# Second gate's modulation weights: load moved from the top-k stage to the output-projection stage, with its buffers, semaphores and matmul spread

A Trainium2 kernel in raw Bass, reviewed for correctness before it was run.

## The reference

~~~python
import jax, jax.numpy as jnp
from jax import lax
import numpy as np
D_MODEL = 1024
BATCH = 1
SEQ = 2048
DEPTH = 1
CTX_LEN = 256
GRID_W = 64
CONV_WIDTH = 512
HGRN_WIDTH = 512
MIX_WIDTH = CONV_WIDTH + HGRN_WIDTH
HGRN_HEAD_DIM = 128
HGRN_HEADS = HGRN_WIDTH // HGRN_HEAD_DIM
CONV_K = 31
CONV_PAD = (CONV_K - 1) // 2
CHUNK = 64
N_EXPERTS = 16
EXPERT_FF = D_MODEL
CAPACITY_FACTOR = 2
N_MOD = 6
EPS = 1e-6
OFF_CONV_A = 0
OFF_CONV_B = OFF_CONV_A + CONV_WIDTH
OFF_Q = OFF_CONV_B + CONV_WIDTH
OFF_I = OFF_Q + HGRN_WIDTH
OFF_FF = OFF_I + HGRN_WIDTH
OFF_FB = OFF_FF + HGRN_WIDTH
OFF_G = OFF_FB + HGRN_WIDTH
IN_COLS = OFF_G + HGRN_WIDTH
kernel_name = 'hymba_conformer_hgrn2_ecmoe_dit'
def rmsnorm(x, g):
    xf = x.astype(jnp.float32)
    y = xf * lax.rsqrt(jnp.mean(xf * xf, axis=-1, keepdims=True) + EPS)
    return (y * g.astype(jnp.float32)).astype(x.dtype)
def layernorm(x, g, b):
    xf = x.astype(jnp.float32)
    mu = jnp.mean(xf, axis=-1, keepdims=True)
    xc = xf - mu
    y = xc * lax.rsqrt(jnp.mean(xc * xc, axis=-1, keepdims=True) + EPS)
    return (y * g.astype(jnp.float32) + b.astype(jnp.float32)).astype(x.dtype)
def modulation(cvec, w, b):
    m = jnp.einsum('bd,de->be', jax.nn.silu(cvec), w) + b
    return [t[:, None, :] for t in jnp.split(m, N_MOD, axis=-1)]
def modulate(h, shift, scale):
    return h * (1 + scale) + shift
def dwconv_seq(u, taps):
    ch = u.shape[-1]
    return lax.conv_general_dilated(u, taps[:, None, :], window_strides=(1,),
                                    padding=[(CONV_PAD, CONV_PAD)],
                                    dimension_numbers=('NWC', 'WIO', 'NWC'),
                                    feature_group_count=ch)
def dwconv_grid(u, taps):
    b, n, ch = u.shape
    rows = n // GRID_W
    g = u.reshape(b, rows, GRID_W, ch)
    half = ch // 2
    dn = ('NHWC', 'HWIO', 'NHWC')
    horiz = lax.conv_general_dilated(g[..., :half], taps[None, :, None, :half], (1, 1),
                                     [(0, 0), (CONV_PAD, CONV_PAD)], dimension_numbers=dn,
                                     feature_group_count=half)
    vert = lax.conv_general_dilated(g[..., half:], taps[:, None, None, half:], (1, 1),
                                    [(CONV_PAD, CONV_PAD), (0, 0)], dimension_numbers=dn,
                                    feature_group_count=ch - half)
    return jnp.concatenate([horiz, vert], axis=-1).reshape(b, n, ch)
def conv_module(proj, taps, bias, ln_g, ln_b, conv_fn):
    u = proj[..., OFF_CONV_A:OFF_CONV_B] * jax.nn.sigmoid(proj[..., OFF_CONV_B:OFF_Q])
    u = conv_fn(u, taps) + bias
    return jax.nn.silu(layernorm(u, ln_g, ln_b))
def split_heads(t):
    b, n, _ = t.shape
    return t.reshape(b, n, HGRN_HEADS, HGRN_HEAD_DIM).transpose(0, 2, 1, 3)
def merge_heads(t):
    b, h, n, d = t.shape
    return t.transpose(0, 2, 1, 3).reshape(b, n, h * d)
def forget_gate(f_logits, lb):
    f = lb + (1.0 - lb) * jax.nn.sigmoid(f_logits.astype(jnp.float32))
    return split_heads(jnp.log(f)), split_heads(1.0 - f)
def gla_scan(k, v, log_f, s0, q=None):
    def to_chunks(t):
        b, h, n, d = t.shape
        return t.reshape(b, h, n // CHUNK, CHUNK, d).transpose(2, 0, 1, 3, 4)
    causal = jnp.tril(jnp.ones((CHUNK, CHUNK), dtype=bool))
    def step(state, xs):
        if q is None:
            kc, vc, gc = xs
        else:
            qc, kc, vc, gc = xs
        b = jnp.cumsum(gc, axis=2)
        b_last = b[:, :, -1:, :]
        k_dec = kc * jnp.exp(b_last - b)
        new_state = (jnp.exp(b_last[:, :, 0, :, None]) * state
                     + jnp.einsum('bhck,bhcv->bhkv', k_dec, vc))
        if q is None:
            return new_state, None
        o_inter = jnp.einsum('bhtk,bhkv->bhtv', qc * jnp.exp(b), state)
        diff = b[:, :, :, None, :] - b[:, :, None, :, :]
        decay = jnp.exp(jnp.where(causal[:, :, None], diff, -jnp.inf))
        scores = jnp.einsum('bhtk,bhsk,bhtsk->bhts', qc, kc, decay)
        o = o_inter + jnp.einsum('bhts,bhsv->bhtv', scores, vc)
        return new_state, o
    inputs = (k, v, log_f) if q is None else (q, k, v, log_f)
    xs = tuple(to_chunks(t) for t in inputs)
    state, o = lax.scan(step, s0, xs)
    if q is None:
        return state, None
    nc, b, h, cl, dv = o.shape
    return state, o.transpose(1, 2, 0, 3, 4).reshape(b, h, nc * cl, dv)
def hgrn_bidir(p_i, p_ff, p_fb, lb_l, s0_f, s0_b, q=None):
    v = split_heads(p_i.astype(jnp.float32))
    logf_f, k_f = forget_gate(p_ff, lb_l[0])
    logf_b, k_b = forget_gate(p_fb, lb_l[1])
    rev = lambda t: t[:, :, ::-1]
    qh = None if q is None else split_heads(q.astype(jnp.float32))
    s_f, o_f = gla_scan(k_f, v, logf_f, s0_f, qh)
    s_b, o_b = gla_scan(rev(k_b), rev(v), rev(logf_b), s0_b, None if qh is None else rev(qh))
    if q is None:
        return None, s_f, s_b
    return o_f + rev(o_b), s_f, s_b
def hgrn_readout(o, g, norm_g):
    y = o * lax.rsqrt(jnp.mean(o * o, axis=-1, keepdims=True) + EPS)
    return merge_heads(y) * norm_g.astype(jnp.float32) * jax.nn.silu(g.astype(jnp.float32))
def token_mixer(h, p, lb_l, conv_fn, s0_f, s0_b):
    proj = jnp.einsum('bnd,dc->bnc', h, p['w_in'])
    conv_out = conv_module(proj, p['taps'], p['conv_bias'], p['ln_g'], p['ln_b'], conv_fn)
    o, s_f, s_b = hgrn_bidir(proj[..., OFF_I:OFF_FF], proj[..., OFF_FF:OFF_FB],
                             proj[..., OFF_FB:OFF_G], lb_l, s0_f, s0_b,
                             q=proj[..., OFF_Q:OFF_I])
    hg = hgrn_readout(o, proj[..., OFF_G:IN_COLS], p['hgrn_g']).astype(h.dtype)
    mixed = jnp.concatenate([conv_out.astype(h.dtype), hg], axis=-1)
    return jnp.einsum('bnc,cd->bnd', mixed, p['w_out']), s_f, s_b
def expert_choice_ffn(h, p):
    b, n, d = h.shape
    cap = CAPACITY_FACTOR * n // N_EXPERTS
    logits = jnp.einsum('bnd,de->bne', h, p['router']).astype(jnp.float32)
    probs = jax.nn.softmax(logits, axis=-1)
    gate, idx = lax.top_k(probs.transpose(0, 2, 1), cap)
    xs = jax.vmap(lambda hb, ib: hb[ib])(h, idx)
    hid = (jax.nn.silu(jnp.einsum('becd,edf->becf', xs, p['w_gate']))
           * jnp.einsum('becd,edf->becf', xs, p['w_up']))
    out = jnp.einsum('becf,efd->becd', hid, p['w_down']) * gate[..., None].astype(h.dtype)
    y = jax.vmap(lambda ob, ib: jnp.zeros((n, d), ob.dtype).at[ib.reshape(-1)].add(
        ob.reshape(-1, d)))(out, idx)
    return y.astype(h.dtype)
def setup_inputs(seed: int = 0) -> dict:
    key = jax.random.key(seed)
    ks = jax.random.split(key, 21)
    f32 = jnp.float32
    def nrm(k, shape, scale):
        return jax.random.normal(k, shape, f32) * scale
    return {
        'x': nrm(ks[0], (BATCH, SEQ, D_MODEL), 1.0),
        'c': nrm(ks[1], (BATCH, D_MODEL), 1.0),
        'ctx': nrm(ks[2], (BATCH, CTX_LEN, D_MODEL), 1.0),
        'c_ctx': nrm(ks[3], (D_MODEL,), 1.0),
        'ada_w': nrm(ks[4], (DEPTH, D_MODEL, N_MOD * D_MODEL), D_MODEL ** -0.5),
        'ada_b': nrm(ks[5], (DEPTH, N_MOD * D_MODEL), 0.02),
        'norm1_g': 1.0 + nrm(ks[6], (DEPTH, D_MODEL), 0.02),
        'w_in': nrm(ks[7], (DEPTH, D_MODEL, IN_COLS), D_MODEL ** -0.5),
        'conv_taps': nrm(ks[8], (DEPTH, CONV_K, CONV_WIDTH), CONV_K ** -0.5),
        'conv_bias': nrm(ks[9], (DEPTH, CONV_WIDTH), 0.02),
        'conv_ln_g': 1.0 + nrm(ks[10], (DEPTH, CONV_WIDTH), 0.02),
        'conv_ln_b': nrm(ks[11], (DEPTH, CONV_WIDTH), 0.02),
        'hgrn_lb_logits': nrm(ks[12], (DEPTH + 1, 2, HGRN_WIDTH), 0.5),
        'hgrn_norm_g': 1.0 + nrm(ks[13], (DEPTH, HGRN_WIDTH), 0.02),
        'w_out': nrm(ks[14], (DEPTH, MIX_WIDTH, D_MODEL), MIX_WIDTH ** -0.5),
        'norm2_g': 1.0 + nrm(ks[15], (DEPTH, D_MODEL), 0.02),
        'router_w': nrm(ks[16], (DEPTH, D_MODEL, N_EXPERTS), D_MODEL ** -0.5),
        'w_gate': nrm(ks[17], (DEPTH, N_EXPERTS, D_MODEL, EXPERT_FF), D_MODEL ** -0.5),
        'w_up': nrm(ks[18], (DEPTH, N_EXPERTS, D_MODEL, EXPERT_FF), D_MODEL ** -0.5),
        'w_down': nrm(ks[19], (DEPTH, N_EXPERTS, EXPERT_FF, D_MODEL), EXPERT_FF ** -0.5),
        'final_g': 1.0 + nrm(ks[20], (D_MODEL,), 0.02),
    }
def reference(x, c, ctx, c_ctx, ada_w, ada_b, norm1_g, w_in, conv_taps, conv_bias,
              conv_ln_g, conv_ln_b, hgrn_lb_logits, hgrn_norm_g, w_out, norm2_g,
              router_w, w_gate, w_up, w_down, final_g):
    lower_bounds = jnp.cumsum(jax.nn.softmax(hgrn_lb_logits.astype(jnp.float32), axis=0),
                              axis=0)[:DEPTH]
    bsz = x.shape[0]
    zero_state = jnp.zeros((bsz, HGRN_HEADS, HGRN_HEAD_DIM, HGRN_HEAD_DIM), jnp.float32)
    for l in range(DEPTH):
        p = {'w_in': w_in[l], 'taps': conv_taps[l], 'conv_bias': conv_bias[l],
             'ln_g': conv_ln_g[l], 'ln_b': conv_ln_b[l], 'hgrn_g': hgrn_norm_g[l],
             'w_out': w_out[l], 'router': router_w[l], 'w_gate': w_gate[l],
             'w_up': w_up[l], 'w_down': w_down[l]}
        sh1, sc1, g1, sh2, sc2, g2 = modulation(c, ada_w[l], ada_b[l])
        csh1, csc1, cg1, csh2, csc2, cg2 = modulation(c_ctx[None, :], ada_w[l], ada_b[l])
        h_ctx = modulate(rmsnorm(ctx, norm1_g[l]), csh1, csc1)
        if l == DEPTH - 1:
            p_ctx = jnp.einsum('bnd,dc->bnc', h_ctx, w_in[l][:, OFF_I:OFF_G])
            _, s_f, s_b = hgrn_bidir(p_ctx[..., :HGRN_WIDTH],
                                     p_ctx[..., HGRN_WIDTH:2 * HGRN_WIDTH],
                                     p_ctx[..., 2 * HGRN_WIDTH:], lower_bounds[l],
                                     zero_state, zero_state)
        else:
            mix_ctx, s_f, s_b = token_mixer(h_ctx, p, lower_bounds[l], dwconv_seq,
                                            zero_state, zero_state)
            ctx = ctx + cg1 * mix_ctx
            ctx = ctx + cg2 * expert_choice_ffn(modulate(rmsnorm(ctx, norm2_g[l]), csh2, csc2), p)
        h = modulate(rmsnorm(x, norm1_g[l]), sh1, sc1)
        mix, _, _ = token_mixer(h, p, lower_bounds[l], dwconv_grid, s_f, s_b)
        x = x + g1 * mix
        x = x + g2 * expert_choice_ffn(modulate(rmsnorm(x, norm2_g[l]), sh2, sc2), p)
    return rmsnorm(x, final_g)
_drawn_inputs = setup_inputs
def setup_inputs(seed=0):
    import zlib
    import numpy as np
    out = dict(_drawn_inputs(seed))
    spreads = {}
    factors = {'ctx': 6.908,
     'c_ctx': 5.569,
     'norm1_g': 2.703,
     'conv_bias': 16.882,
     'conv_ln_g': 34.736,
     'conv_ln_b': 38.463,
     'hgrn_norm_g': 13.742,
     'final_g': 8.747,
     'norm2_g': 8.0}
    for name, (base, spread) in spreads.items():
        noise = np.random.default_rng([zlib.crc32(name.encode()), seed]).standard_normal(out[name].shape)
        drawn = base * np.exp(spread * noise) if base else spread * noise
        out[name] = __import__('jax').numpy.asarray(drawn.astype(out[name].dtype))
    for name, factor in factors.items():
        out[name] = (out[name] * factor).astype(out[name].dtype)
    return out
~~~

## The kernel before

This version passed the check below.

Parts that the change does not touch are left out, as marked.

~~~python
from contextlib import ExitStack
import concourse.bass as bass
from concourse import mybir
F32 = mybir.dt.float32
BF16 = mybir.dt.bfloat16
I32 = mybir.dt.int32
U32 = mybir.dt.uint32
ACT = mybir.ActivationFunctionType
ALU = mybir.AluOpType
AX = mybir.AxisListType
P = 128
D = 1024
KD = D // P
T = 2048
TC = 256
NT = T // P
SEG = 512
NSEG = T // SEG
CW = 512
NCT = CW // P
HEADS = 4
TAPS = 31
PAD = (TAPS - 1) // 2
GW = 64
GH = T // GW
CH = 32
NE = 16
CAP = 2 * T // NE
EPS = 1e-6
COL_A, COL_B, COL_Q, COL_I, COL_FF, COL_FB, COL_G = [512 * j for j in range(7)]
ROWW = D + NE
NOT_A_SLOT = 1000.0
class Mem:
    def __init__(self, nc, ctx, side=None):
        self.nc, self.ctx, self.side = nc, ctx, side
    def sb(self, name, shape, dt=F32):
        return self.ctx.enter_context(self.nc.sbuf_tensor(name, shape, dt, side=self.side))
    def ps(self, name, shape, dt=F32):
        return self.ctx.enter_context(self.nc.psum_tensor(name, shape, dt))
    def sem(self, name):
        return self.nc.alloc_semaphore(name)
    def sems(self, name, n):
        return [self.sem(f"{name}{i}") for i in range(n)]
def wait(engine, sem, value):
# ... lines 45 to 57 left out
def modulate_stage(nc, K, I, scr, CW_):
    NCH = 4
    LATER = (4, 5)
    groups = [(0, 2)] + [(2 + 4 * s, 4) for s in range(NSEG)]
    NQ = len(groups) * KD
    with nc.cleanup_on_exit(), ExitStack() as ctx:
# ... lines 64 to 82 left out
        adab2 = m.sb("adab2", [1, 2, SEG])
        c_in, col_in, adab_in, ada_in, x_in = (m.sem("c_in"), m.sem("col_in"), m.sem("adab_in"), m.sems("ada_in", NCH + 2),
                                               m.sems("x_in", len(groups)))
        c_th, c_sil, c_mix, row_out = m.sem("c_th"), m.sem("c_sil"), m.sem("c_mix"), m.sem("row_out")
        mod_ps, mod_sb, modc_ps, modc_sb = m.sem("mod_ps"), m.sem("mod_sb"), m.sem("modc_ps"), m.sem("modc_sb")
        a1_ok, ss_ok, std_ok, rstd_ok, xn_ok = m.sem("a1_ok"), m.sem("ss_ok"), m.sem("std_ok"), m.sem("rstd_ok"), m.sem("xn_ok")
        tp_ps, hi_ok, hf_ok, lod_ok, lop_ok = (m.sem("tp_ps"), m.sem("hi_ok"), m.sem("hf_ok"), m.sem("lod_ok"),
                                               m.sem("lop_ok"))
        ada_v = I["ada_w"][0].rearrange("(p k) e -> p k e", k=KD)
        def rows_of(g):
            if g < 2:
# ... lines 94 to 109 left out
        with nc.Block() as block:
            @block.sync
            def _(sp):
                sp.dma_start(cc[:, 0, :], I["c"].rearrange("a (p k) -> (a p) k", k=KD)).then_inc(c_in, 16)
                sp.dma_start(cc[:, 1, :], I["c_ctx"].rearrange("(p k) -> p k", k=KD)).then_inc(c_in, 16)
                for n in range(NCH):
                    sp.dma_start(big[:, n], ada_v[:, :, n * SEG:(n + 1) * SEG]).then_inc(ada_in[n], 16)
                    if n == 0:
                        sp.dma_start(adab, I["ada_b"][:, 0:NCH * SEG].rearrange("a (n e) -> a n e", e=SEG))\
                            .then_inc(adab_in, 16)
                        sp.dma_start(adab2[:], I["ada_b"][:, 4 * SEG:6 * SEG].rearrange("a (n e) -> a n e", e=SEG))\
                            .then_inc(adab_in, 16)
                for g, (t0, n) in enumerate(groups):
# ... lines 123 to 126 left out
                for n in LATER:
                    if n == 4:
                        sp.wait_ge(mod_ps, NCH)
                    else:
                        sp.wait_ge(tp_ps, 2 * KD)
                    sp.dma_start(later(n), ada_v[:, :, n * SEG:(n + 1) * SEG]).then_inc(ada_in[n], 16)
                for s in range(4):
                    CW_.load(sp, s)
# ... lines 135 to 284 left out
class ConvWeights:
    SLAB = [(COL_A, 0), (COL_B, 1), (COL_A + P, 2), (COL_B + P, 3)]
# ... lines 287 to 289 left out
    def __init__(self, m, I):
        self.st = m.sb("wst", [P, 4, KD, P])
        self.loaded = m.sems("cw_in", 4)
        self.src = I["w_in"][0].rearrange("(k p) n -> p k n", p=P)
    def load(self, sp, s):
        col = self.SLAB[s][0]
        sp.dma_start(self.st[:, s % 4], self.src[:, :, col:col + P]).then_inc(self.loaded[s % 4], 16)
class GateWeights:
    def __init__(self, m, I, st):
# ... lines 299 to 301 left out
        self.lo = st[:, 3].rearrange("p k n -> p (k n)").bitcast(BF16).rearrange("p (d k n) -> p d k n", d=2, k=KD)
        self.loaded, self.hi_ok, self.lo_ok = m.sems("hw_in", 2), m.sem("hw_hi"), m.sem("hw_lo")
        self.lbr = m.sb("lbr", [P, 2, 2, HEADS])
        self.lbd = m.sb("lbd", [P, 2, HEADS])
# ... lines 306 to 312 left out
def conv_stage(nc, K, I, scr, CW_, GW_):
    SLAB = CW_.SLAB
    JV = 2 + NT
    WITH_U = 3 * NSEG
    WITH_TAPS = 17
    WITH_LN = 5
    KIND = [("v", j) for j in range(JV)] + [(what, r) for what in "qg" for r in range(HEADS * NSEG)]
    LN_JOBS = []
# ... lines 321 to 326 left out
    REST = range(LN_JOBS[-1][-1] + 1, len(KIND))
    JOBS = len(KIND)
    MOD_JOB = [j for j in range(JOBS) if KIND[j][0] == "mod"]
    EH = SEG // 2
    with nc.cleanup_on_exit(), ExitStack() as ctx:
# ... lines 332 to 354 left out
        pjob = [m.ps(f"pjob{i}", [P, SEG]) for i in range(4)]
        job_ps, job_ok, job_out = m.sem("job_ps"), m.sem("job_ok"), m.sems("job_out", 2)
        late_out = m.sems("late_out", 2)
        par_in, par_ok = m.sem("par_in"), m.sem("par_ok")
        w_in, w_hi, w_lo = CW_.loaded, m.sem("cw_hi"), m.sem("cw_lo")
        ada_in, adab_in, ada_ok = m.sems("cada_in", 2), m.sem("cadab_in"), m.sem("cada_ok")
        ab_ps, b_th, u_ok, tap_ok = m.sem("ab_ps"), m.sem("b_th"), m.sem("u_ok"), m.sem("tap_ok")
        sx_ok, ss_ok = m.sem("sx_ok"), m.sem("css_ok")
        mu_ps, xc_ok, sq_ok, va_ps, sd_ok, rs_ok = (m.sem("mu_ps"), m.sem("xc_ok"), m.sem("sq_ok"), m.sem("va_ps"),
                                                    m.sem("sd_ok"), m.sem("rs_ok"))
        y_ok, yh_ok, t_ok, o_ok, mh_ok, ml_ok = (m.sem("y_ok"), m.sem("yh_ok"), m.sem("t_ok"), m.sem("o_ok"),
                                                 m.sem("mh_ok"), m.sem("ml_ok"))
        m_out = m.sems("m_out", 2)
        ada_v = I["ada_w"][0].rearrange("(p k) e -> p k e", k=KD)
        LATE = range(JOBS - 3, JOBS)
        def to_store(j):
# ... lines 371 to 376 left out
        with nc.Block() as block:
            @block.sync
            def _(sp):
# ... lines 380 to 382 left out
                def load_ada(e):
                    c0 = 6 * SEG + e * EH
                    sp.dma_start(ada[:, e % 2], ada_v[:, :, c0:c0 + EH]).then_inc(ada_in[e % 2], 16)
                sp.wait_ge(tap_ok, NCT * TAPS)
                load_ada(0)
# ... lines 388 to 411 left out
            def _(pool):
                with nc.allow_non_contiguous_dma(reason="per-channel constants into columns"):
# ... lines 414 to 418 left out
                    pool.dma_start(lg[:, 1, :], I["conv_ln_b"][0].rearrange("(c p) -> p c", p=P)).then_inc(par_in, 16)
                    pool.dma_start(adab[:], I["ada_b"][0, 6 * SEG:10 * SEG].rearrange("(n e) -> n e", e=SEG))\
                        .then_inc(adab_in, 16)
                    pool.dma_start(GW_.ng[:], I["hgrn_norm_g"][0].rearrange("(h p) -> p h", p=P)).then_inc(GW_.par_in, 16)
# ... lines 423 to 517 left out
            def _(dve):
# ... lines 519 to 541 left out
                for c in range(NCT):
# ... lines 543 to 549 left out
                    for k in range(TAPS):
# ... lines 551 to 553 left out
                        if c < NCT // 2:
                            lo, hi = max(0, -off), GW - max(0, off)
                            o, i = a3[:, :, lo:hi], u3[:, :, lo + off:hi + off]
                        else:
                            lo, hi = max(0, -off), GH - max(0, off)
                            o, i = acc[:, lo * GW:hi * GW], up[:, (lo + off) * GW:(hi + off) * GW]
                        dve.wait_ge(tap_ok, steps)
# ... lines 561 to 704 left out
def heads_stage(nc, K, I, scr, GW_):
    UNITS = [(0, -1), (1, -1), (0, 0), (1, 3), (0, 1), (1, 2), (0, 2), (1, 1), (0, 3), (1, 0)]
    NU = len(UNITS)
    NX = NU - 2
    BLK = P // CH
    ST = SEG // P
    SMW = 15
    CHAIN = sum((TC if s < 0 else SEG) // P + 1 for _, s in UNITS)
    READ = [2, 1, 3, 0]
    AFTER = 6
# ... lines 715 to 731 left out
    def X(h, i):
        h, i = at(h, i)
        return h * NX + max(0, i - 2)
    def C(h, i):
        h, i = at(h, i)
# ... lines 737 to 744 left out
    with nc.cleanup_on_exit(), ExitStack() as ctx:
# ... lines 746 to 753 left out
        G = m.sb("G", [P, 2, SEG])
        KK = m.sb("KK", [P, 2, SEG])
        B = m.sb("B", [P, 2, SEG])
        E = m.sb("E", [P, 2, SEG])
        QI = m.sb("QI", [P, 2, SEG])
        KT = m.sb("KT", [P, 2, SEG])
        AT = m.sb("AT", [P, 2, SEG])
        KX = m.sb("KX", [P, 2, ST * BLK * P])
        S = m.sb("S", [P, 2, ST + 1, P])
# ... lines 763 to 781 left out
        w_in, w_hi, w_lo = GW_.loaded, GW_.hi_ok, GW_.lo_ok
        vc_in, q_in, v_in, g_in = m.sem("vc_in"), m.sems("q_in", NSEG), m.sems("v_in", NSEG), m.sem("g_in")
        pj_ps, th_ok, f_ok, kk_ok, lf_ok, b_ok = (m.sem("pj_ps"), m.sem("hth_ok"), m.sem("f_ok"), m.sem("kk_ok"),
                                                  m.sem("lf_ok"), m.sem("b_ok"))
# ... lines 786 to 791 left out
        y_ok, tg_ok, sg_ok, hm_ok, hmh_ok, hml_ok = (m.sem("hy_ok"), m.sem("tg_ok"), m.sem("sg_ok"), m.sem("hm_ok"),
                                                     m.sem("hmh_ok"), m.sem("hml_ok"))
        m_out = m.sems("hm_out", 2)
        lt_ok, lg_ok, lp_ok = m.sem("lt_ok"), m.sem("lg_ok"), m.sem("lp_ok")
        ow_in, ow_hi, mx_in = m.sems("how_in", 4), m.sem("how_hi"), m.sem("hmx_in")
        LAST = HEADS - 1
        ltg = [tg[:, 0], tg[:, 1], G[:, 0], G[:, 1]]
# ... lines 799 to 826 left out
        with nc.Block() as block:
            @block.sync
            def _(sp):
# ... lines 830 to 858 left out
                def one(h, prev, cur, nxt):
# ... lines 860 to 863 left out
                    if cur:
                        wait(sp, sg_ok, h * NSEG)
                        sp.dma_start(gT[:], scr["g"][bass.ds(h, 1)].rearrange("h p t -> p (h t)")).then_inc(g_in, 16)
                    if nxt:
                        load(h + 1)
# ... lines 869 to 947 left out
            def _(act):
# ... lines 949 to 1001 left out
                def half_tanh(r, j):
                    wait(act, g_in, r * 16 + 16)
                    if j >= 2:
                        wait(act, hm_ok, r * NSEG + j - 1)
# ... lines 1006 to 1047 left out
                def last_tanh():
                    wait(act, g_in, 16 * HEADS)
                    wait(act, hm_ok, LAST * NSEG)
                    wait(act, lf_ok, U(LAST, NU))
# ... lines 1052 to 1269 left out
            def _(pe):
# ... lines 1271 to 1359 left out
                        near = there(i + 1, prev, cur, nxt)
                        if near:
                            transposes(h, i + 1)
                        for n in range(ST * BLK):
                            if ahead and n < 12:
                                project(h, i + 3, 12 + n)
                            if near:
                                score(h, i + 1, n)
                def last_mean(j):
                    wait(pe, osq_ok, LAST * NSEG + j + 1)
                    wait(pe, ln_ok, LAST * NSEG + max(1, j - 1))
                    nc.tensor.matmul(lpm[j][:], K["mean_p"][:], sqb[:, j % 2], start=True, stop=True).then_inc(ms_ps, 1)
                heads(pe, one)
                last_mean(1)
                for mm in range(2 * ST):
                    output(LAST, NU - 1, mm)
                last_mean(2)
                last_mean(3)
class Selection:
    NCK = P // NE
    W = T // (P // NE)
    STEPS = 15
    def __init__(self, m):
        self.Z = m.sb("Z", [P, 2, P])
        self.pr = m.sb("pr", [P, self.W])
        self.onesw = m.sb("onesw", [P, self.W])
        self.apart = m.sb("apart", [P, P], I32)
        self.same = m.sb("same", [P, P], BF16)
        self.before = m.sb("before", [P, P], BF16)
        self.cst, self.same_ok = m.sem("tcst"), m.sem("same_ok")
        self.x1_out, self.row_out = m.sems("x1_out", 2), m.sems("orow_out", 2)
    def constants(self, nc, pool, K):
        nc.gpsimd.iota(self.apart[:], [[0, self.NCK], [1, NE]], base=P, channel_multiplier=-1).then_inc(self.cst, 1)
        nc.gpsimd.memset(self.onesw[:], 1.0).then_inc(self.cst, 1)
        nc.gpsimd.iota(K["iot"][:], [[1, P]], base=0, channel_multiplier=0,
                       allow_small_or_imprecise_dtypes=True).then_inc(self.cst, 1)
        pool.wait_ge(self.same_ok, 2)
        nc.gpsimd.affine_select(out=self.before[:], in_=self.same[:], compare_op=ALU.is_ge, fill=0.0, base=-1,
                                pattern=[[1, P]], channel_multiplier=-1).then_inc(self.cst, 1)
    def same_expert(self, nc, dve):
        dve.wait_ge(self.cst, 1)
        nc.vector.tensor_scalar(self.apart[:], self.apart[:], NE - 1, None, ALU.bitwise_and).then_inc(self.same_ok, 1)
        dve.wait_ge(self.same_ok, 1)
        nc.vector.tensor_scalar(self.same[:], self.apart[:], 0.0, None, ALU.is_equal).then_inc(self.same_ok, 1)
def outproj_stage(nc, K, I, scr, SEL):
    with nc.cleanup_on_exit(), ExitStack() as ctx:
        m = Mem(nc, ctx)
        whi, wlo = K["out_hi"], K["out_lo"]
        rw = m.sb("rw", [P, KD, NE])
        mrow = m.sb("mrow", [P, 3, D])
        n2r = m.sb("n2r", [P, D])
        xt = m.sb("xt", [P, 2, D])
        mx = K["out_mx"]
        t1 = m.sb("t1", [P, 2, D])
        x1 = m.sb("x1", [P, 2, D])
        junk = m.sb("ojunk", [P, D])
        st = m.sb("st", [P, 2, 4])
        h2 = m.sb("h2", [P, 2, D])
        row32 = m.sb("row", [P, 2, ROWW], I32)
        row = row32[:].bitcast(BF16)
        prob = row32[:, :, D:ROWW].bitcast(F32)
# ... lines 1421 to 1428 left out
        sc_ok = m.sem("osc_ok")
        x_in, m_in = m.sems("ox_in", 2), m.sems("om_in", 2)
        out_ps, t1_ok, x1_ok, ss_ok, sd_ok, rs_ok, hn_ok, h2_ok = (
            m.sems("oo_ps", 2), m.sems("ot1", 2), m.sems("ox1", 2), m.sems("oss", 2), m.sems("osd", 2),
            m.sems("ors", 2), m.sems("ohn", 2), m.sems("oh2", 2))
        hi_ok, lo_ok, tp_ps, tp_ok, lg_ps, mx_ok, ex_ok, ri_ok, pr_ok = (
            m.sems("ohi", 2), m.sems("olo", 2), m.sems("otp", 2), m.sems("otc", 2), m.sems("olg", 2), m.sems("omx", 2),
            m.sems("oex", 2), m.sems("ori", 2), m.sems("opr", 2))
        pt_ps, zp_ok = m.sem("oppt"), m.sem("ozp")
        x1_out, row_out = SEL.x1_out, SEL.row_out
        def steps(engine, step):
            def two(i):
# ... lines 1441 to 1449 left out
        with nc.Block() as block:
            @block.sync
            def _(sp):
                def load_mixed(t, p, n):
                    wait(sp, out_ps[p], n)
                    sp.dma_start(mx[p], scr["mixed"][bass.ds(t, 1), :, :, :, :].rearrange("t p a c j -> (t p) a c j"))\
                        .then_inc(m_in[p], 16)
                for t in range(2):
                    sp.dma_start(mx[t][:, :, KD - 1:KD], scr["mixed"][t, :, :, KD - 1:KD, :]).then_inc(m_in[t], 16)
                def load_x(t, p, n):
                    wait(sp, x1_ok[p], n)
                    sp.dma_start(xt[:, p], tile_rows(I["x"][0], t)).then_inc(x_in[p], 16)
                def store_x1(t, p, n):
                    wait(sp, x1_ok[p], n + 1)
                    sp.dma_start(tile_rows(scr["y"], t), x1[:, p]).then_inc(x1_out[p], 16)
                def store_row(t, p, n):
                    wait(sp, pr_ok[p], n + 1)
                    wait(sp, lo_ok[p], n + 1)
                    sp.dma_start(tile_rows(scr["rows"], t), row32[:, p]).then_inc(row_out[p], 16)
                for t in range(2):
                    load_x(t, t, 0)
                def two(i):
                    for p in range(2):
                        t = i * 2 + p
                        load_mixed(t + 2, p, i + 1)
                        load_x(t + 2, p, i + 1)
                        store_x1(t, p, i)
                        if p == 1:
                            store_row(t - 1, 0, i)
                        elif not (isinstance(i, int) and i == 0):
                            store_row(t - 1, 1, i - 1)
                peeled(sp, NT // 2 - 1, two)
                store_x1(NT - 2, 0, NT // 2 - 1)
                store_row(NT - 3, 1, NT // 2 - 2)
                store_x1(NT - 1, 1, NT // 2 - 1)
                store_row(NT - 2, 0, NT // 2 - 1)
                store_row(NT - 1, 1, NT // 2 - 1)
            @block.gpsimd
            def _(pool):
                SEL.constants(nc, pool, K)
                wait(pool, r_in, 80)
                def front(t, p, n):
                    wait(pool, x_in[p], n * 16 + 16)
                    wait(pool, t1_ok[p], n + 1)
                    wait(pool, x1_out[p], n * 16)
                    wait(pool, hn_ok[p], n)
                    nc.gpsimd.tensor_tensor(x1[:, p], xt[:, p], t1[:, p], ALU.add).then_inc(x1_ok[p], 1)
                    wait(pool, hn_ok[p], n + 1)
                    nc.gpsimd.tensor_tensor(h2[:, p], h2[:, p], mrow[:, 2], ALU.add).then_inc(h2_ok[p], 1)
                steps(pool, lambda t, p, n, have: front(t, p, n) if have[0] else None)
            @block.scalar
            def _(act):
                for j, r in enumerate((0, 2, 1)):
                    act.dma_start(mrow[:, j], scr["modrows"][2 * r:2 * r + 2, :].rearrange("a n -> (a n)")
                                  .partition_broadcast(P)).then_inc(r_in, 16)
                act.dma_start(n2r[:], I["norm2_g"][0].partition_broadcast(P)).then_inc(r_in, 16)
                act.dma_start(rw[:], I["router_w"][0].rearrange("(k p) e -> p k e", p=P)).then_inc(r_in, 16)
                for w in range(2, 4):
                    ks = slice(2 * w, 2 * w + 2)
                    nc.scalar.activation(whi[:, ks], K["out_st"][:, ks], ACT.Copy).then_inc(w_hi, 1)
                def front(t, p, n):
# ... lines 1511 to 1535 left out
            def _(dve):
# ... lines 1537 to 1542 left out
                wait(dve, sc_ok, 1)
                SEL.same_expert(nc, dve)
                def gated(t, p, n):
                    wait(dve, out_ps[p], n + 1)
# ... lines 1547 to 1559 left out
                def route(t, p, n):
                    wait(dve, lg_ps[p], n + 1)
                    nc.vector.tensor_reduce(nm[:, p, 0:1], plg, AX.X, ALU.max, negate=True).then_inc(mx_ok[p], 1)
                    wait(dve, ex_ok[p], n + 1)
                    nc.vector.reciprocal(nm[:, p, 2:3], nm[:, p, 1:2]).then_inc(ri_ok[p], 1)
                    wait(dve, ri_ok[p], n + 1)
                    nc.vector.tensor_scalar(SEL.Z[:, p, bass.ds(n * NE, NE)], pe_[:, p], nm[:, p, 2:3], None, ALU.mult)\
                        .then_inc(zp_ok, 1)
                    nc.vector.tensor_scalar(prob[:, p, :], pe_[:, p], nm[:, p, 2:3], None, ALU.mult)\
# ... lines 1569 to 1577 left out
                wait(dve, pt_ps, 1)
                nc.vector.tensor_copy(SEL.pr[:], ppr[:, 0:2 * P]).then_inc(sc_ok, 1)
            @block.tensor
            def _(pe):
# ... lines 1582 to 1625 left out
                for p in range(2):
                    last = nc.tensor.transpose(ppr[:, p * P:(p + 1) * P], SEL.Z[:, p], K["ident"][:])
                last.then_inc(pt_ps, 1)
class ExpertWeights:
    FH = SEG
    NB = 6
    NS = 3
    HALVES = 2 * NB
    HEAD_START = 6
    HALF_OF = [0, 0, 1, 1, 0, 1]
    def __init__(self, m, I):
# ... lines 1637 to 1639 left out
        self.lo = m.sb("mwlo", [P, self.NB, KD, self.FH], BF16)
        self.loaded, self.hi_ok, self.lo_ok = m.sems("mw_in", self.NS), m.sem("mw_hi"), m.sems("mw_lo", self.NS)
    def load(self, sp, e, b):
        src = self.mats[b][0, bass.ds(e, 1), :, :].rearrange("e (k p) n -> p (e k) n", p=P)
# ... lines 1644 to 1650 left out
    nc.vector.tensor_scalar(R[:, :, :, 2], hv, pcol, None, ALU.mult).then_inc(done, 1)
    nc.vector.tensor_tensor(R[:, :, :, 3], hv, tv, ALU.mult).then_inc(done, 1)
    dve.wait_ge(done, before + 2)
    nc.vector.tensor_scalar(R[:, :, :, 0], R[:, :, :, 2], -1.0, pcol, ALU.mult, ALU.add).then_inc(done, 1)
    nc.vector.scalar_tensor_tensor(R[:, :, :, 1], R[:, :, :, 3], -1.0, tv, ALU.mult, ALU.add).then_inc(done, 1)
def topk_stage(nc, K, I, scr, EW, SEL):
    NCK, W, STEPS = SEL.NCK, SEL.W, SEL.STEPS
    with nc.cleanup_on_exit(), ExitStack() as ctx:
        m = Mem(nc, ctx)
        pr, onesw, same, before = SEL.pr, SEL.onesw, SEL.same, SEL.before
        near = Mem(nc, ctx, "right")
        tmp = near.sb("tmp", [P, 3, W])
        gt = near.sb("gt", [P, W])
        eq = near.sb("eq", [P, W])
        cg = near.sb("cg", [P, W])
        ce = near.sb("ce", [P, W])
        slot = near.sb("slot", [P, W])
        cand = near.sb("cand", [P, 2, 3])
        cnt3 = near.sb("cnt3", [P, 2, 3], BF16)
        acc = near.sb("accp", [P, 2, 4])
        cnt = near.sb("cnt", [P, 2], BF16)
        base = near.sb("base", [P, 4])
        sT = m.sb("sT", [P, NE, NCK, 2])
        hi, pcol, tcol, R = K["hi"], K["pcol"], K["tcol"], K["R"]
        pc = m.ps("pc", [P, SEG])
        pc2 = m.ps("pc2", [P, SEG])
        ptr = m.ps("ptr", [P, 4, P])
        col_ok, c_ok, cnt_ok, tot, a_ok, t_ok = (m.sem("tcol_ok"), m.sem("tc_ok"), m.sem("tcnt"), m.sem("ttot"),
                                                 m.sem("ta_ok"), m.sem("tt_ok"))
        gada = m.sb("gada", [P, 2, KD, SEG])
        gadab = m.sb("gadab", [1, 2, SEG])
        grow = m.sb("grow", [1, 2, SEG])
        pg = [m.ps(f"pg{i}", [P, SEG]) for i in range(2)]
        g_in, gb_in, g_ps, g_sb, g_out = m.sems("gada_in", 2), m.sem("gadab_in"), m.sem("g_ps"), m.sem("g_sb"), m.sem("g_out")
        ada_v = I["ada_w"][0].rearrange("(p k) e -> p k e", k=KD)
        fin, ofs, slo, trp, ve = m.sem("tfin"), m.sem("tofs"), m.sem("tslo"), m.sem("ttrp"), m.sem("tve")
        with nc.Block() as block:
            @block.scalar
            def _(act):
                for r in range(EW.HEAD_START):
                    b, ks = EW.half(r)
                    act.wait_ge(EW.loaded[b], 16)
                    nc.scalar.activation(EW.hi[:, b, ks], EW.st[:, b, ks], ACT.Copy).then_inc(EW.hi_ok, 1)
                for n in range(2):
                    act.wait_ge(g_ps, n + 1)
                    nc.scalar.activation(grow[:, n], pg[n][0:1, :], ACT.Copy).then_inc(g_sb, 1)
            @block.sync
            def _(sp):
                for i in range(2):
                    sp.wait_ge(SEL.x1_out[i], 16 * NT // 2)
                    sp.wait_ge(SEL.row_out[i], 16 * NT // 2)
                sp.dma_start(gadab[:], I["ada_b"][:, 10 * SEG:12 * SEG].rearrange("a (n e) -> a n e", e=SEG))\
                    .then_inc(gb_in, 16)
                for b in range(2):
                    sp.dma_start(gada[:, b], ada_v[:, :, (10 + b) * SEG:(11 + b) * SEG]).then_inc(g_in[b], 16)
                for b in range(EW.NS):
                    EW.load(sp, 0, b)
                sp.wait_ge(g_sb, 2)
                sp.dma_start(scr["modrows"][6:8, :].rearrange("(a n) e -> a n e", a=1), grow[:]).then_inc(g_out, 16)
                sp.wait_ge(g_out, 16)
            @block.gpsimd
            def _(pool):
                nc.gpsimd.iota(pcol[:], [[0, 1]], base=0, channel_multiplier=1,
                               allow_small_or_imprecise_dtypes=True).then_inc(col_ok, 1)
                nc.gpsimd.iota(tcol[:], [[2, NCK], [1, 2]], base=0, channel_multiplier=0,
                               allow_small_or_imprecise_dtypes=True).then_inc(col_ok, 1)
                for r in range(EW.HEAD_START - 1):
                    b, ks = EW.half(r)
                    pool.wait_ge(EW.hi_ok, r + 1)
                    nc.gpsimd.tensor_tensor(EW.lo[:, b, ks], EW.st[:, b, ks], EW.hi[:, b, ks], ALU.subtract)\
                        .then_inc(EW.lo_ok[b], 1)
            @block.vector
            def _(dve):
                nc.vector.memset(acc[:, 0, 3:4], 0.0).then_inc(t_ok, 1)
                for b in range(STEPS):
                    p = b % 2
                    dve.wait_ge(t_ok, b + 1)
                    for j in range(3):
                        nc.vector.tensor_scalar(cand[:, p, j:j + 1].bitcast(U32), acc[:, p, 3:4].bitcast(U32),
                                                (j + 1) << (2 * (STEPS - 1 - b)), None, ALU.bitwise_or).then_inc(c_ok, 1)
                    for j in range(3):
                        dve.wait_ge(c_ok, 3 * b + j + 1)
                        if b >= 1:
                            dve.wait_ge(cnt_ok, 3 * b + j - 2)
# ... lines 1735 to 1739 left out
                    dve.wait_ge(a_ok, b + 1)
                    nc.vector.tensor_reduce(acc[:, 1 - p, 3:4], acc[:, p], AX.X, ALU.max).then_inc(t_ok, 1)
                thr = acc[:, STEPS % 2, 3:4]
                dve.wait_ge(t_ok, STEPS + 1)
                nc.vector.tensor_scalar(gt[:], pr[:], thr, None, ALU.is_gt, ALU.add, accum_out=cnt[:, 0:1])\
                    .then_inc(fin, 1)
# ... lines 1746 to 1752 left out
                nc.vector.tensor_copy(base[:, 3:4], pc2[:, 2:3]).then_inc(ve, 1)
                dve.wait_ge(ve, 4)
                nc.vector.tensor_scalar(base[:, 1:2], pc2[:, 1:2], -(NOT_A_SLOT + 1.0), base[:, 3:4], ALU.add, ALU.add)\
                    .then_inc(ve, 1)
                nc.vector.scalar_tensor_tensor(cg[:], cg[:], base[:, 0:1], gt[:], ALU.add, ALU.mult).then_inc(ve, 1)
                dve.wait_ge(ve, 5)
                nc.vector.tensor_scalar(base[:, 2:3], base[:, 1:2], -1.0, float(CAP) - NOT_A_SLOT - 1.0, ALU.mult, ALU.add)\
                    .then_inc(ve, 1)
                dve.wait_ge(ve, 7)
                nc.vector.scalar_tensor_tensor(eq[:], ce[:], base[:, 2:3], eq[:], ALU.is_le, ALU.mult).then_inc(ve, 1)
                dve.wait_ge(ve, 8)
                nc.vector.scalar_tensor_tensor(ce[:], ce[:], base[:, 1:2], eq[:], ALU.add, ALU.mult).then_inc(ve, 1)
                dve.wait_ge(ve, 9)
                nc.vector.scalar_tensor_tensor(slot[:], cg[:], NOT_A_SLOT, ce[:], ALU.add, ALU.add).then_inc(slo, 1)
                dve.wait_ge(trp, 1)
                for half in range(2):
                    nc.vector.tensor_copy(sT[:, :, :, half], ptr[:, half, :].rearrange("p (c e) -> p e c", e=NE))\
                        .then_inc(ve, 1)
                dve.wait_ge(ve, 11)
                sv = sT[:].rearrange("p e c h -> p e (c h)")
                nc.vector.tensor_scalar(hi[:], sv, float(P), None, ALU.is_ge).then_inc(ve, 1)
                dve.wait_ge(ve, 12)
                nc.vector.scalar_tensor_tensor(K["place"][:], hi[:], -float(P), sv, ALU.mult, ALU.add).then_inc(ve, 1)
                dve.wait_ge(col_ok, 2)
                list_rows(nc, dve, K, 0, 1, ve, 13)
            @block.tensor
            def _(pe):
                def second_gate(i):
                    n, k = divmod(i, KD)
                    if k == 0:
                        pe.wait_ge(g_in[n], 16)
                        pe.wait_ge(gb_in, 16)
                    nc.tensor.matmul(pg[n][0:1, :], K["sil"][:, k:k + 1], gada[:, n, k, :], start=(k == 0), stop=False)
                    if k == KD - 1:
                        nc.tensor.matmul(pg[n][0:1, :], K["ones"][0:1, 0:1], gadab[0:1, n, :], start=False, stop=True)\
                            .then_inc(g_ps, 1)
                for b in range(STEPS):
                    p = b % 2
                    pe.wait_ge(cnt_ok, 3 * b + 3)
                    nc.tensor.matmul(pc[:, 4 * p:4 * p + 3], same[:], cnt3[:, p], start=True, stop=True).then_inc(tot, 1)
                    for i in range(max(0, b - 6) * 2 * KD // 9, max(0, b - 5) * 2 * KD // 9):
                        second_gate(i)
                pe.wait_ge(fin, 2)
                nc.tensor.matmul(pc2[:, 0:2], before[:], cnt[:], start=True, stop=True)
                nc.tensor.matmul(pc2[:, 2:3], same[:], cnt[:, 0:1], start=True, stop=True).then_inc(ofs, 1)
                pe.wait_ge(slo, 1)
                for half in range(2):
                    last = nc.tensor.transpose(ptr[:, half, :], slot[:, half * P:(half + 1) * P], K["ident"][:])
                last.then_inc(trp, 1)
def moe_stage(nc, K, I, scr, EW, out):
    NB, NS, HALVES, HEAD_START = EW.NB, EW.NS, EW.HALVES, EW.HEAD_START
    wst, whi, wlo, w_in, w_hi, w_lo = EW.st, EW.hi, EW.lo, EW.loaded, EW.hi_ok, EW.lo_ok
    with nc.cleanup_on_exit(), ExitStack() as ctx:
        m = Mem(nc, ctx)
        rows32 = m.sb("mrows", [P, 2, ROWW], I32)
        rows = rows32[:].bitcast(BF16)
        probs = rows32[:].bitcast(F32)
        xhi = m.sb("xhi", [P, KD, CAP], BF16)
        xlo = m.sb("xlo", [P, KD, CAP], BF16)
        thb = m.sb("thb", [P, 2, CAP])
        hb = m.sb("hb", [P, 2, CAP])
        fhi = m.sb("fhi", [P, KD, CAP], BF16)
        flo = m.sb("flo", [P, KD, CAP], BF16)
        ysb = m.sb("ysb", [P, 2, D])
        g2 = m.sb("g2", [P, D])
        oneh = m.sb("oneh", [P, NT, P], BF16)
        Re = m.sb("Re", [P, NT, 4], BF16)
        iot = K["iot"]
        idf = m.sb("idf", [P, 4])
        idn = m.sb("idn", [P, 2], I32)
# ... lines 1823 to 1835 left out
        oh_ok, id_ps, idf_ok, id_ok, idc_ok, gt_ok = (m.sem("oh_ok"), m.sem("id_ps"), m.sem("idf_ok"), m.sem("id_ok"),
                                                      m.sem("idc_ok"), m.sem("gt_ok"))
        got, tx_ps, tx_ok = m.sem("got"), m.sem("tx_ps"), m.sems("tx_ok", 2)
        gu_ps, mth_ok, sg_ok, hid_ok, fhi_ok, flo_ok = (m.sem("gu_ps"), m.sem("mth_ok"), m.sem("msg_ok"), m.sem("hid_ok"),
                                                        m.sem("fhi_ok"), m.sem("flo_ok"))
        d_ps, y_ok, put = m.sem("d_ps"), m.sem("my_ok"), m.sem("put")
        fg_in, yt_in, yt_sq, yt_sd, yt_rs, yt_ok, yt_out = (m.sem("fg_in"), m.sems("yt_in", 4), m.sem("yt_sq"), m.sem("yt_sd"),
                                                            m.sem("yt_rs"), m.sem("yt_ok"), m.sem("yt_out"))
        yg_in, yg_ok, yg_sq, yg_ms, yg_sd, yg_rs, yn_ok, yg_out = (
            m.sem("yg_in"), m.sem("yg_ok"), m.sem("yg_sq"), m.sem("yg_ms"), m.sem("yg_sd"), m.sem("yg_rs"), m.sem("yn_ok"),
            m.sem("yg_out"))
        LAST = NE - 1
        GROUPS = [0, 1, 3, 2]
        ORDER = [4 * g + i for g in GROUPS for i in range(4)]
# ... lines 1850 to 1858 left out
        with nc.Block() as block:
# ... lines 1860 to 2125 left out
            def _(pe):
# ... lines 2127 to 2149 left out
                def body(e, nxt):
# ... lines 2151 to 2181 left out
                    for q in range(4):
                        s, c = q // 2, q % 2
                        wait(pe, y_ok, e * 4 + max(0, q - 1))
                        for k in range(KD):
                            if q == 0 and k == KD - 1:
# ... lines 2187 to 2200 left out
def build(nc, I, out, debug=False):
    kind = "ExternalOutput" if debug else "Internal"
    scr = {
        "modrows": nc.dram_tensor("s_modrows", [8, SEG], F32, kind=kind).ap(),
        "q": nc.dram_tensor("s_q", [HEADS, P, T], F32, kind=kind).ap(),
        "g": nc.dram_tensor("s_g", [HEADS, P, T], F32, kind=kind).ap(),
        "v": nc.dram_tensor("s_v", [HEADS, P, TC // P + NT, P], F32, kind=kind).ap(),
        "mixed": nc.dram_tensor("s_mixed", [NT, P, 2, KD, P], BF16, kind=kind).ap(),
        "rows": nc.dram_tensor("s_rows", [T, ROWW], I32, kind=kind).ap(),
        "y": nc.dram_tensor("s_y", [T, D], F32, kind=kind).ap(),
    }
    with ExitStack() as whole:
        m = Mem(nc, whole)
        selecting = ExitStack()
        K = {"ident": m.sb("ident", [P, P]), "identb": m.sb("identb", [P, P], BF16), "ones": m.sb("ones", [P, P]),
# ... lines 2216 to 2228 left out
        with ExitStack() as mixer:
# ... lines 2230 to 2232 left out
            CW_ = ConvWeights(mm, I)
            GW_ = GateWeights(mm, I, CW_.st)
# ... lines 2235 to 2243 left out
            SEL = Selection(Mem(nc, selecting, "right"))
            outproj_stage(nc, K, I, scr, SEL)
        K["hi"] = m.sb("hi", [P, NE, NT], BF16)
        K["place"] = m.sb("place", [P, NE, NT])
        K["R"] = m.sb("R", [P, NE, NT, 4], BF16)
        with nc.cleanup_on_exit(), ExitStack() as experts:
            EW = ExpertWeights(Mem(nc, experts), I)
            topk_stage(nc, K, I, scr, EW, SEL)
            selecting.close()
            moe_stage(nc, K, I, scr, EW, out)
_INS = ["x", "c", "ctx", "c_ctx", "ada_w", "ada_b", "norm1_g", "w_in", "conv_taps", "conv_bias", "conv_ln_g",
        "conv_ln_b", "hgrn_lb_logits", "hgrn_norm_g", "w_out", "norm2_g", "router_w", "w_gate", "w_up", "w_down",
        "final_g"]
DEBUG = False
def kernel(**inputs):
# ... lines 2259 to 2263 left out
    for name in _INS:
        a = np.ascontiguousarray(inputs[name])
        arrays[f"in_{name}"] = a
        aps[name] = nc.dram_tensor(f"in_{name}", a.shape, mybir.dt.from_np(a.dtype), kind="ExternalInput").ap()
    o = nc.dram_tensor("out_0", (1, T, D), F32, kind="ExternalOutput").ap()
# ... lines 2269 to 2272 left out
~~~

## The change

The last two 512-column slabs of `ada_w` and their bias produce the gate of the expert branch. Their load is now issued at the start of the output projection, so 4 MiB of traffic hides under that stage and the expert weights come first in the top-k stage. The buffers and two semaphores move into `Selection`, which outlives both stages. The 16 gate matmuls are spread evenly over the 15 threshold steps instead of being held for the late ones.

~~~diff
--- before.py
+++ after.py
@@ -1385,10 +1385,18 @@
         self.onesw = m.sb("onesw", [P, self.W])
         self.apart = m.sb("apart", [P, P], I32)
         self.same = m.sb("same", [P, P], BF16)
         self.before = m.sb("before", [P, P], BF16)
+        self.gada = m.sb("gada", [P, 2, KD, SEG])
+        self.gadab = m.sb("gadab", [1, 2, SEG])
         self.cst, self.same_ok = m.sem("tcst"), m.sem("same_ok")
+        self.g_in, self.gb_in = m.sem("gada_in"), m.sem("gadab_in")
         self.x1_out, self.row_out = m.sems("x1_out", 2), m.sems("orow_out", 2)
+    def load_gate(self, sp, I):
+        ada_v = I["ada_w"][0].rearrange("(p k) e -> p k e", k=KD)
+        for n in range(2):
+            sp.dma_start(self.gada[:, n], ada_v[:, :, (10 + n) * SEG:(11 + n) * SEG]).then_inc(self.g_in, 16)
+        sp.dma_start(self.gadab[:], I["ada_b"][:, 10 * SEG:12 * SEG].rearrange("a (n e) -> a n e", e=SEG)).then_inc(self.gb_in, 16)
     def constants(self, nc, pool, K):
         nc.gpsimd.iota(self.apart[:], [[0, self.NCK], [1, NE]], base=P, channel_multiplier=-1).then_inc(self.cst, 1)
         nc.gpsimd.memset(self.onesw[:], 1.0).then_inc(self.cst, 1)
         nc.gpsimd.iota(K["iot"][:], [[1, P]], base=0, channel_multiplier=0,
@@ -1477,8 +1485,9 @@
                         if p == 1:
                             store_row(t - 1, 0, i)
                         elif not (isinstance(i, int) and i == 0):
                             store_row(t - 1, 1, i - 1)
+                SEL.load_gate(sp, I)
                 peeled(sp, NT // 2 - 1, two)
                 store_x1(NT - 2, 0, NT // 2 - 1)
                 store_row(NT - 3, 1, NT // 2 - 2)
                 store_x1(NT - 1, 1, NT // 2 - 1)
@@ -1676,14 +1685,12 @@
         pc2 = m.ps("pc2", [P, SEG])
         ptr = m.ps("ptr", [P, 4, P])
         col_ok, c_ok, cnt_ok, tot, a_ok, t_ok = (m.sem("tcol_ok"), m.sem("tc_ok"), m.sem("tcnt"), m.sem("ttot"),
                                                  m.sem("ta_ok"), m.sem("tt_ok"))
-        gada = m.sb("gada", [P, 2, KD, SEG])
-        gadab = m.sb("gadab", [1, 2, SEG])
+        gada, gadab = SEL.gada, SEL.gadab
         grow = m.sb("grow", [1, 2, SEG])
         pg = [m.ps(f"pg{i}", [P, SEG]) for i in range(2)]
-        g_in, gb_in, g_ps, g_sb, g_out = m.sems("gada_in", 2), m.sem("gadab_in"), m.sem("g_ps"), m.sem("g_sb"), m.sem("g_out")
-        ada_v = I["ada_w"][0].rearrange("(p k) e -> p k e", k=KD)
+        g_in, gb_in, g_ps, g_sb, g_out = SEL.g_in, SEL.gb_in, m.sem("g_ps"), m.sem("g_sb"), m.sem("g_out")
         fin, ofs, slo, trp, ve = m.sem("tfin"), m.sem("tofs"), m.sem("tslo"), m.sem("ttrp"), m.sem("tve")
         with nc.Block() as block:
             @block.scalar
             def _(act):
@@ -1698,12 +1705,8 @@
             def _(sp):
                 for i in range(2):
                     sp.wait_ge(SEL.x1_out[i], 16 * NT // 2)
                     sp.wait_ge(SEL.row_out[i], 16 * NT // 2)
-                sp.dma_start(gadab[:], I["ada_b"][:, 10 * SEG:12 * SEG].rearrange("a (n e) -> a n e", e=SEG))\
-                    .then_inc(gb_in, 16)
-                for b in range(2):
-                    sp.dma_start(gada[:, b], ada_v[:, :, (10 + b) * SEG:(11 + b) * SEG]).then_inc(g_in[b], 16)
                 for b in range(EW.NS):
                     EW.load(sp, 0, b)
                 sp.wait_ge(g_sb, 2)
                 sp.dma_start(scr["modrows"][6:8, :].rearrange("(a n) e -> a n e", a=1), grow[:]).then_inc(g_out, 16)
@@ -1778,10 +1781,10 @@
             @block.tensor
             def _(pe):
                 def second_gate(i):
                     n, k = divmod(i, KD)
-                    if k == 0:
-                        pe.wait_ge(g_in[n], 16)
+                    if i == 0:
+                        pe.wait_ge(g_in, 32)
                         pe.wait_ge(gb_in, 16)
                     nc.tensor.matmul(pg[n][0:1, :], K["sil"][:, k:k + 1], gada[:, n, k, :], start=(k == 0), stop=False)
                     if k == KD - 1:
                         nc.tensor.matmul(pg[n][0:1, :], K["ones"][0:1, 0:1], gadab[0:1, n, :], start=False, stop=True)\
@@ -1789,9 +1792,9 @@
                 for b in range(STEPS):
                     p = b % 2
                     pe.wait_ge(cnt_ok, 3 * b + 3)
                     nc.tensor.matmul(pc[:, 4 * p:4 * p + 3], same[:], cnt3[:, p], start=True, stop=True).then_inc(tot, 1)
-                    for i in range(max(0, b - 6) * 2 * KD // 9, max(0, b - 5) * 2 * KD // 9):
+                    for i in range(b * 2 * KD // STEPS, (b + 1) * 2 * KD // STEPS):
                         second_gate(i)
                 pe.wait_ge(fin, 2)
                 nc.tensor.matmul(pc2[:, 0:2], before[:], cnt[:], start=True, stop=True)
                 nc.tensor.matmul(pc2[:, 2:3], same[:], cnt[:, 0:1], start=True, stop=True).then_inc(ofs, 1)
~~~

## The check

The check is the build for the chip, then a run in the instruction-level simulator with its race detector on. The run must end, and the outputs must be finite and agree with the reference within bounds. The ways it can end:

A. it passes
B. a data race: two accesses to the same memory (SBUF, PSUM or DRAM) that nothing orders, a PSUM bank conflict among them
C. a semaphore race: a wait that different increments can meet, or an increment or clear that is not ordered with a wait and can change what the wait sees
D. deadlock or hang: instructions wait on each other for ever, whether the build finds the cycle, the simulator stops, or the run times out
E. NaN or inf turns up in an output or on the way
F. wrong values: finite, but they differ from the reference by more than the check allows
G. a read of memory that was never written or still holds another tile's data, or an access out of bounds
H. the build refuses the kernel: no space, an operand or instruction that the hardware rules do not allow, or a check of the builder such as low-precision accumulation
I. the chip stops the program with an error

## The review, before the run

**Semaphore counts.** `g_in` takes two DMAs of 16, and PE waits once with `pe.wait_ge(g_in, 32)`. Only both completions together reach 32. `gb_in` takes 16 against a wait for 16. `load_gate` stands before `peeled(...)`, so it runs once. Both semaphores belong to `Selection`, like `x1_out`, and cross the stage boundary the same way. Safe.

**Matmul spread.** `range(b * 16 // 15, (b + 1) * 16 // 15)` gives one index for b = 0..13 and two (14, 15) for b = 14. All 16 run in order. `pg[0]`, `pg[1]` and `pc` are separate banks, so `start=True` on `pc` clears nothing of the gate. Safe.

**Deadlock.** PE's new wait at step 0 depends only on DMAs issued a stage earlier. ACT and SP keep their order. Safe.

**Lifetime of `gada`.** It is written after the heads stage ends and read in top-k. It is freed by `selecting.close()` after the top-k block. Safe.

**Space.** `Selection` grows by 32768 + 4096 bytes per partition, to 40960.
- Output projection: the mixer is about 90.1 KB if the bf16 hi/lo activations (73728) and `wst` (16384) are its bulk. Visible locals are about 62.1 KB, plus perhaps 8 KB hidden. With `Selection` that is about 202 KB above the base constants.
- Top-k, which already built: `EW` 147456, `sT`/`gada`/`gadab`/`grow` 41984, right side about 12.4 KB, `K["hi"]`/`place`/`R` 3584. That is about 205 KB.

The new peak should fit, though hidden lines leave some doubt.

**Ordering the old load supplied (least trusted).** The output projection ends with stores of `x1` and `row32` still in flight. Nothing in that stage waits for the last `x1_out` and `row_out` increments. The Trainium skill's DMA page says only the full semaphore count shows that a transfer is done, so an engine barrier is not enough. SP alone waits for them, at the start of top-k: `sp.wait_ge(SEL.row_out[i], 16 * NT // 2)`.

The early DVE scratch is on the right side (`near`), away from those buffers. `sT` is on the left: `sT = m.sb("sT", [P, NE, NCK, 2])`.

Before the change the chain to DVE was: SP waits `row_out`, SP issues `gada`, PE waits `g_in[n]`, PE increments `trp`, DVE waits `trp`, DVE writes `sT`. Now `g_in` is raised by DMAs issued before those stores, so PE's wait says nothing about `row_out`. DVE's other waits (`t_ok`, `c_ok`, `cnt_ok`, `tot`, `a_ok`, `fin`, `ofs`, `ve`) come from DVE or from PE, which now waits only on DVE and the early gate load. `col_ok` comes from Pool's initial iotas. No path from SP's wait reaches the `sT` copy.

**Do the bytes overlap?** Offsets are from the end of the base constants, taking a left-growing stack:
- `sT` starts at 3584 + 147456 = 151040 and ends at 152064.
- `row32` starts at 90112 + 53792 = 143904 plus a few hundred bytes of small mixer tensors, and is 8320 long. Its second half covers about 148.1–152.3 KB.

`sT` lands inside `row32[:, 1]`, the source of `store_row(NT - 1, 1, ...)`. If the mixer held several KB more, it would land in `row32[:, 0]`, whose last store is also unwaited. In time the store ends long before the fifteenth step, so values would likely be right. A detector that follows semaphores would still report a DVE write against a DMA read.

**Other left-side writers.** `grow` is written by ACT after `act.wait_ge(EW.loaded[b], 16)`, hence after SP's waits. `EW.hi` and `EW.lo` are ordered the same way. `K["hi"]`, `place` and `R` lie near offset 0, away from the stores. Safe.

**Numerics.** Operands and accumulation order are unchanged.

Chances: A 21%, B 62%, C 3%, D 2%, E 1%, F 1%, G 2%, H 7%, I 1%.
Forecast: B.

## The result

The version failed with a data race.

~~~text
RaceCondition: Single-core race (core 0)
WRITE(sT) without proper synchronization with prior op READ(row) that updates orow_out1 to 128, but this WRITE only waited on orow_out1 >= 112 since its last clear or decrement (82 increments before that are not counted). The prior op is SDMA packets on HWDGE queue of SP (qSPDynamicHW) engines 0,1,2,3,4,5,6,7,8,9,10,11,12,13,14,15 (#232 on engine 0).
Prior Instruction I-9661 :  SP DMACopy wait:S[olo1]>=8 out=[dt.int32@s_rows_set+1996800:[[1040, 128], [1, 1040]]] in=[dt.int32@row_set+1040:[[2080, 128], [1, 1040]]] queue=qSPDynamicHW mode=Copy oob_is_err=True cce_op=AluOpType.bypass single_packet=False ant_dge_precooked=True  update:S[orow_out1]+=16
Current Instruction I-10750 : DVE TensorCopy wait:S[ttrp]>=1 out=[dt.float32@sT_set:[[256, 128], [2, 128]]] in=[dt.float32@ptr_set:[[512, 128], [1, 16], [16, 8]]]  update:S[tve]++1
~~~

## The repair

A later version passed the same check. Against the failing version:

~~~diff
--- before.py
+++ after.py
@@ -1673,27 +1673,27 @@
         eq = near.sb("eq", [P, W])
         cg = near.sb("cg", [P, W])
         ce = near.sb("ce", [P, W])
         slot = near.sb("slot", [P, W])
         cand = near.sb("cand", [P, 2, 3])
         cnt3 = near.sb("cnt3", [P, 2, 3], BF16)
         acc = near.sb("accp", [P, 2, 4])
         cnt = near.sb("cnt", [P, 2], BF16)
         base = near.sb("base", [P, 4])
-        sT = m.sb("sT", [P, NE, NCK, 2])
+        sT = near.sb("sT", [P, NE, NCK, 2])
         hi, pcol, tcol, R = K["hi"], K["pcol"], K["tcol"], K["R"]
         pc = m.ps("pc", [P, SEG])
         pc2 = m.ps("pc2", [P, SEG])
         ptr = m.ps("ptr", [P, 4, P])
         col_ok, c_ok, cnt_ok, tot, a_ok, t_ok = (m.sem("tcol_ok"), m.sem("tc_ok"), m.sem("tcnt"), m.sem("ttot"),
                                                  m.sem("ta_ok"), m.sem("tt_ok"))
         gada, gadab = SEL.gada, SEL.gadab
-        grow = m.sb("grow", [1, 2, SEG])
+        grow = near.sb("grow", [1, 2, SEG])
         pg = [m.ps(f"pg{i}", [P, SEG]) for i in range(2)]
         g_in, gb_in, g_ps, g_sb, g_out = SEL.g_in, SEL.gb_in, m.sem("g_ps"), m.sem("g_sb"), m.sem("g_out")
         fin, ofs, slo, trp, ve = m.sem("tfin"), m.sem("tofs"), m.sem("tslo"), m.sem("ttrp"), m.sem("tve")
         with nc.Block() as block:
             @block.scalar
             def _(act):
                 for r in range(EW.HEAD_START):
                     b, ks = EW.half(r)
                     act.wait_ge(EW.loaded[b], 16)
~~~

## Which parts matter

Each of these was run through the same check:

- only the part of the repair at lines 1682 to 1682 (from `sT = m.sb("sT", [P, NE, NCK, 2])`) of the failing version: passed the check
- only the part of the repair at lines 1690 to 1690 (from `grow = m.sb("grow", [1, 2, SEG])`) of the failing version: failed with a data race, as before

## Why

**Which bytes.** The prior op reads `row_set+1040` and writes `s_rows_set+1996800`. One half of `row32` is `ROWW` = 1040 words, so the source is half 1. 1996800 / 1040 = 1920 = 15 × 128, so the destination is tile 15. Its wait is `S[olo1]>=8`. This is `store_row(NT - 1, 1, NT // 2 - 1)`, the last store of the output projection. Half 1 is stored eight times, for tiles 1, 3, …, 15, so this store takes `orow_out1` from 112 to 128.

The current op writes `sT` at offset 0 with step 2, after `S[ttrp]>=1`. It is the `half` = 0 copy of `nc.vector.tensor_copy(sT[:, :, :, half], ...)`. When the output projection's tensors are freed, `sT` on the left side takes bytes that `row` held.

**The lost order.** No printed line of the output projection waits for that store. In the lines shown only SP does, at the start of top-k: `sp.wait_ge(SEL.row_out[i], 16 * NT // 2)`, that is 128.

Before the change, SP issued the `gada` loads after this wait. PE waited for `g_in[0]` at step 6, because `max(0, b - 6) * 2 * KD // 9` starts index 0 there. PE later raised `trp`, and DVE waited for `trp` before writing `sT`. So the store was ordered before the copy, through a semaphore that belonged to another buffer.

The change issues those loads at `SEL.load_gate(sp, I)`, ahead of `peeled(...)` and so ahead of every row store. PE's `pe.wait_ge(g_in, 32)` can now be met while the last store is in flight. The remaining waits on the way to `trp` are met by DVE, PE and the early loads. The tool says the same: the write "only waited on orow_out1 >= 112", one store short.

Neither tensor's declaration moved. `sT` stays the first `m.sb` on the left in top-k, and the buffers added to `Selection` are on the right. From the lines shown, the shared bytes were there before the change too, harmless because ordered.

**The repair.** `sT = near.sb("sT", ...)` puts `sT` on the right side. That line alone passed, so it is the cure. It is a real one and does not merely silence the check: the copy no longer touches the bytes being read. It restores no order, however. DVE still reaches top-k without knowing that the last row store has landed, and any left-side tensor that DVE writes early over the same bytes would race again.

`grow = near.sb("grow", ...)` has nothing to do with this failure; alone it failed as before. ACT writes `grow` after `act.wait_ge(EW.loaded[b], 16)` in its head-start loop, and SP issues those loads after its `row_out` waits.

Another repair would keep `sT` in place and let DVE wait for `SEL.row_out[1]` ≥ 128 (and the other `row_out` and `x1_out` counts) before the copy (not run).

**Not settled.** The line that gave DVE its knowledge of 112 is not printed; a wait before it refills half 1 of `row` would fit. The exact offset of `sT` inside `row` is not shown. Nor is it shown whether other pairs that involve `sT` would have been reported, since one race is printed; with `sT` alone moved, none was.

## On a chip

The bytes are really shared and nothing on a chip would order the two, so a late store could write slot numbers from `sT` into tile 15 of `s_rows`; the Trainium skill's DMA page says that only the full semaphore count shows a transfer has finished. By the code, DVE goes through fifteen threshold steps, each with a PE round trip, before the copy, so one store of about half a megabyte would normally be done and harm is unlikely. No chip run is shown.

## The review in hindsight

The review was right and named the exact pair: the `sT` copy against `store_row(NT - 1, 1, ...)`. The deciding step was to write out the old chain from SP's `row_out` wait through `gada`, `g_in` and `trp` to DVE, and then to see that "`g_in` is raised by DMAs issued before those stores". It then listed the other semaphores DVE waits on and found that none came from SP after its wait.

The offset arithmetic rested on guessed sizes for the mixer and on an assumed left-growing stack, and it said so. The tool confirms half 1, which that arithmetic gave.

One small weakness: the right-side scratch was called "away from those buffers" with no numbers, although space was estimated to be nearly full. The runs that passed bear the statement out.

## What to carry to other kernels

When a load moves to an earlier stage, list what its old issue point had waited for, and which engines learned of it only through that load's semaphore. Then check every buffer in the later stage that reuses freed bytes: each engine's first write to it needs an ordered path from the completion of every DMA that may still read or write them. An end-of-stage store whose completion only one engine waits for may order nothing for the others until something issued after that wait reaches them. Moving the reused buffer elsewhere can remove the conflict but leaves the missing order for the next buffer placed there.
